# A change to a kernel

A Trainium2 kernel in Tile for eight cores. Each change is traced through the code before it is run; then its result is given, and at the end why.

## The inputs

From the reference program:

~~~python
D_MODEL = 1024
BATCH = 1
SEQ = 512
DEPTH = 2
CHUNK = 64
D_MIX = D_MODEL
CONV_CH = D_MIX // 4
CONV_WIDTH = 31
HEAD_DIM = 64
N_Q_HEADS = (D_MIX // 2) // HEAD_DIM
N_KV_HEADS = 2
Q_PER_KV = N_Q_HEADS // N_KV_HEADS
ATTN_WIDTH = N_Q_HEADS * HEAD_DIM
KV_WIDTH = N_KV_HEADS * HEAD_DIM
WINDOW = 128
WINDOW_CHUNKS = WINDOW // CHUNK
ROPE_THETA = 500000.0
ROPE_DIM = HEAD_DIM // 4
GMLP_WIDTH = D_MIX // 4
GMLP_HEADS = 4
GMLP_HEAD_DIM = GMLP_WIDTH // GMLP_HEADS
GMLP_BLOCK = 128
OFF_CONV = 0
OFF_Q = OFF_CONV + 2 * CONV_CH
OFF_K = OFF_Q + ATTN_WIDTH
OFF_V = OFF_K + KV_WIDTH
OFF_GMLP = OFF_V + KV_WIDTH
D_IN = OFF_GMLP + 2 * GMLP_WIDTH
N_EXPERTS = 16
N_GROUPS = 4
EXPERTS_PER_GROUP = N_EXPERTS // N_GROUPS
TOP_K = 2
D_EXPERT = D_MODEL // 2
LN_EPS = 1e-5
DN_ALPHA = (2 * DEPTH) ** 0.25
DN_BETA = (8 * DEPTH) ** -0.25
kernel_name = 'hybrid_conv_swa_gmlp_moe_block'
_drawn_inputs = setup_float32
def setup_float32(seed: int = 0) -> dict:
    key = jax.random.key(0)
    ks = jax.random.split(key, 24)
    f32 = jnp.float32
    def nrm(k, shape, scale):
        return jax.random.normal(k, shape, f32) * scale
    return {
        'x': nrm(ks[0], (BATCH, SEQ, D_MODEL), 1.0),
        'w_in': nrm(ks[1], (DEPTH, D_MODEL, D_IN), D_MODEL ** -0.5),
        'b_in': nrm(ks[2], (DEPTH, D_IN), 0.02),
        'conv_w': nrm(ks[3], (DEPTH, CONV_WIDTH, CONV_CH), CONV_WIDTH ** -0.5),
        'conv_b': nrm(ks[4], (DEPTH, CONV_CH), 0.02),
        'conv_ln_g': 1.0 + nrm(ks[5], (DEPTH, CONV_CH), 0.02),
        'conv_ln_b': nrm(ks[6], (DEPTH, CONV_CH), 0.02),
        'attn_sinks': nrm(ks[7], (DEPTH, N_Q_HEADS), 0.5),
        'gmlp_ln_g': 1.0 + nrm(ks[8], (DEPTH, GMLP_WIDTH), 0.02),
        'gmlp_ln_b': nrm(ks[9], (DEPTH, GMLP_WIDTH), 0.02),
        'gmlp_w_s': nrm(ks[10], (DEPTH, GMLP_HEADS, GMLP_BLOCK, GMLP_BLOCK), GMLP_BLOCK ** -0.5),
        'gmlp_b_s': 1.0 + nrm(ks[11], (DEPTH, GMLP_HEADS, GMLP_BLOCK), 0.02),
        'w_out': nrm(ks[12], (DEPTH, D_MIX, D_MODEL), (D_MIX ** -0.5) * DN_BETA),
        'b_out': nrm(ks[13], (DEPTH, D_MODEL), 0.02),
        'ln_mix_g': 1.0 + nrm(ks[14], (DEPTH, D_MODEL), 0.02),
        'ln_mix_b': nrm(ks[15], (DEPTH, D_MODEL), 0.02),
        'w_router': nrm(ks[16], (D_MODEL, N_EXPERTS), D_MODEL ** -0.5),
        'router_bias': nrm(ks[17], (N_EXPERTS,), 0.01),
        'exp_w_gate': nrm(ks[18], (DEPTH, N_EXPERTS, D_MODEL, D_EXPERT), D_MODEL ** -0.5),
        'exp_w_up': nrm(ks[19], (DEPTH, N_EXPERTS, D_MODEL, D_EXPERT), D_MODEL ** -0.5),
        'exp_w_down': nrm(ks[20], (DEPTH, N_EXPERTS, D_EXPERT, D_MODEL), (D_EXPERT ** -0.5) * DN_BETA),
        'ln_ffn_g': 1.0 + nrm(ks[21], (DEPTH, D_MODEL), 0.02),
        'ln_ffn_b': nrm(ks[22], (DEPTH, D_MODEL), 0.02),
    }
def setup_float32(seed=0):
    import zlib
    import numpy as np
    out = dict(_drawn_inputs(seed))
    spreads = {}
    factors = {'conv_b': 3.059,
     'conv_ln_g': 4.06,
     'conv_ln_b': 5.261,
     'attn_sinks': 29.626,
     'gmlp_ln_g': 5.831,
     'gmlp_ln_b': 7.469,
     'gmlp_b_s': 5.387}
    for name, (base, spread) in spreads.items():
        noise = np.random.default_rng([zlib.crc32(name.encode()), seed]).standard_normal(out[name].shape)
        drawn = base * np.exp(spread * noise) if base else spread * noise
        out[name] = __import__('jax').numpy.asarray(drawn.astype(out[name].dtype))
    for name, factor in factors.items():
        out[name] = (out[name] * factor).astype(out[name].dtype)
    return out
def setup_inputs():
    return {k: jnp.asarray(v).astype(jnp.bfloat16) for k, v in setup_float32(0).items()}
~~~

## The kernel

This version passes the check below. Parts that the changes do not touch are left out, as marked.

~~~python
import numpy as np
import ml_dtypes
from concourse import mybir
import concourse.bass as bass
BF = mybir.dt.bfloat16
F32 = mybir.dt.float32
FH = mybir.dt.float16
ACT = mybir.ActivationFunctionType
ALU = mybir.AluOpType
AX = mybir.AxisListType
RG = [list(range(8))]
ALPHA = 4.0 ** 0.25
EPS = 1e-5
ES = ("core_a", "core_b", "hbm")
def input_shard_spec():
    e = (None, ES, None, None)
    return {"exp_w_gate": e, "exp_w_up": e, "exp_w_down": e}
def _consts():
    p = np.arange(128)
    ident = np.eye(128, dtype=np.float32)
    swp = np.zeros((128, 128), np.float32)
    for m in range(128):
        d = m % 64
        if d < 8:
            swp[m + 8, m] = 1.0
        elif d < 16:
            swp[m - 8, m] = 1.0
    ustr = (p[:, None] < p[None, :]).astype(np.float32)
    iota = np.broadcast_to(np.arange(384)[None, :], (128, 384)).astype(np.float32)
    half = ((p[:, None] % 64 == p[None, :] % 64) / 1024.0).astype(np.float32)
    cb = np.concatenate([ident, swp, ustr, iota, half], axis=1).astype(np.float16)
    d = p % 64
    inv = np.power(np.float32(500000.0), -np.arange(8, dtype=np.float32) / np.float32(8.0))
    rope = np.zeros((8, 128, 770), np.float32)
    for c in range(8):
        own = 64 * c + np.arange(64)
        pos = np.concatenate([own, own, own, own, own - 64, own]).astype(np.float32)
        ang = pos[None, :] * inv[np.minimum(d, 15) % 8][:, None]
        rot = (d < 16)[:, None]
        rope[c, :, 0:384] = np.where(rot, np.cos(ang), 1.0)
        sgn = np.where(d < 8, -1.0, 1.0)[:, None]
        rope[c, :, 384:768] = np.where(rot, sgn * np.sin(ang), 0.0)
        rope[c, :, 768] = 1.0 if c > 0 else 0.0
        rope[c, :, 769] = float(c % 2)
    return cb, rope.astype(np.float16)
def kernel(tc, ins, outs):
    nc = tc.nc
    V, S, G, T, SP = nc.vector, nc.scalar, nc.gpsimd, nc.tensor, nc.sync
    pid = nc.partition_id()
# ... lines 50 to 57 left out
    with ExitStack() as st:
        cp = st.enter_context(tc.sbuf_pool(name="cp", bufs=1))
        wp = st.enter_context(tc.sbuf_pool(name="wp", bufs=1))
        ap_ = st.enter_context(tc.sbuf_pool(name="act", bufs=1))
        sm = st.enter_context(tc.sbuf_pool(name="sm", bufs=2))
        pp = st.enter_context(tc.psum_pool(name="pp", bufs=8))
        def ps(shape, dt=F32, name="ps"):
            return pp.tile(shape, dt, tag="ps", name=name)
        def mm(out, lhsT, rhs, start, stop, skip=False):
            return T.matmul(out, lhsT=lhsT, rhs=rhs, start=start, stop=stop, skip_group_check=skip)
        xown = ap_.tile([128, 512], BF, name="xown0")
        xprv = ap_.tile([128, 512], BF, name="xprv0")
# ... lines 70 to 72 left out
        cb = cp.tile([128, 896], FH, name="cb")
        SP.dma_start(out=cb[:], in_=cb_d[:, :])
        cw = cp.tile([31, 2, 256], BF, name="cw")
        S.dma_start(out=cw[:], in_=ins["conv_w"].rearrange("l k c -> k l c"))
        rows_bin = cp.tile([1, 2, 1792], BF, name="rows_bin")
        S.dma_start(out=rows_bin[:], in_=ins["b_in"][None, :, :])
        prm = cp.tile([12, 128], BF, name="prm")
        for i, nm in enumerate(("conv_ln_g", "conv_ln_b", "gmlp_ln_g")):
            S.dma_start(out=prm[i * 4:i * 4 + 4, :], in_=ins[nm].rearrange("l (c p) -> (l c) p", p=128))
        ident, swp, ustr = (cb[:, i * 128:i * 128 + 128] for i in range(3))
        iota = cb[:, 384:768]
        rope = cp.tile([128, 770], FH, name="rope")
        sink = cp.tile([128, 2, 4], BF, name="sink")
        rows_cb = cp.tile([1, 2, 256], BF, name="rows_cb")
        wsraw = ap_.tile([64, 8, 128], BF, name="wsraw", tag="big2")
        rows_bs = cp.tile([1, 8, 64], BF, name="rows_bs")
        glb = cp.tile([128, 2, 256], BF, name="glb")
        rows_bo = cp.tile([1, 2, 1024], BF, name="rows_bo")
        wr = cp.tile([128, 8, 16], BF, name="wr")
        rbias = cp.tile([64, 16], BF, name="rbias")
# ... lines 93 to 102 left out
        LNP = {}
        def load_ln(l):
            lnp = cp.tile([128, 4, 512], BF, name=f"lnp{l}")
            for i, nm in enumerate(("ln_mix_g", "ln_mix_b", "ln_ffn_g", "ln_ffn_b")):
                for h in range(2):
                    SP.dma_start(out=lnp[h * 64:h * 64 + 64, i, :], in_=ins[nm][l:l + 1, h * 512:h * 512 + 512].broadcast_to([64, 512]))
            LNP[l] = lnp
        def load_win(l, extra=(), gate=None):
            win = wp.tile([128, 8, 1792], BF, tag="win", name=f"win{l}")
# ... lines 112 to 114 left out
            for k in range(8):
                SP.dma_start(out=win[:, k], in_=ins["w_in"][l, k * 128:k * 128 + 128, :])
                if extra:
                    o, i = extra.pop(0)
                    SP.dma_start(out=o, in_=i)
            for o, i in extra:
                SP.dma_start(out=o, in_=i)
            return win
        def load_wo(l, gate=None):
            wo = wp.tile([128, 8, 1024], BF, tag="wo", name=f"wo{l}")
            if gate is not None:
                G.tensor_copy(wo[0:1, :, 0:1], gate.broadcast_to([1, 8, 1]))
            SP.dma_start(out=wo[:, 0:2], in_=ins["w_out"][l, 0:256].rearrange("(k p) f -> p k f", p=128))
            SP.dma_start(out=wo[:, 6:8], in_=ins["w_out"][l, 768:1024].rearrange("(k p) f -> p k f", p=128))
            for j in range(2):
                SP.dma_start(out=wo[j * 64:j * 64 + 64, 2:6], in_=ins["w_out"][l, 256 + j * 256:512 + j * 256].rearrange("(i p) f -> p i f", p=64))
            return wo
        EXPN = {"wg": ("exp_w_gate", 8, 512), "wu": ("exp_w_up", 8, 512), "wd": ("exp_w_down", 4, 1024)}
        def load_exp(l, which, gate=None):
            nm, kk, ff = EXPN[which]
            w = wp.tile([128, 2, kk, ff], BF, name=f"{nm}{l}", tag=nm)
            if gate is not None:
                G.tensor_copy(w[0:1, :, 0:kk:kk // 2, 0:1], gate.broadcast_to([1, 2, 2, 1]))
            for e in range(2):
                src = ins[nm][l, e].rearrange("(k p) f -> p k f", p=128)
                for q in range(2):
                    SP.dma_start(out=w[:, e, q * kk // 2:(q + 1) * kk // 2], in_=src[:, q * kk // 2:(q + 1) * kk // 2])
            return w
        win0 = load_win(0, small)
        W = {0: (win0, load_wo(0))}
        load_ln(0)
        SP.dma_start(out=wr[:], in_=ins["w_router"].rearrange("(k p) e -> p k e", p=128))
        SP.dma_start(out=rbias[:], in_=ins["router_bias"][None, :].broadcast_to([64, 16]))
        X = {0: {"wg": load_exp(0, "wg"), "wu": load_exp(0, "wu")}}
        identb = cp.tile([128, 128], BF, name="identb")
        V.tensor_copy(identb[:], ident)
        half = cp.tile([128, 128], F32, name="half")
        V.tensor_copy(half[:], cb[:, 768:896])
        onesr = cp.tile([1, 512], BF, name="onesr")
        V.memset(onesr[:], 1.0)
        onesh = cp.tile([128, 128], FH, name="onesh")
        V.memset(onesh[:], 1.0)
        RG8 = cp.tile([64, 8], F32, name="RG8")
        V.memset(RG8[:], -1e30)
        onesf = cp.tile([128, 1], F32, name="onesf")
        V.memset(onesf[:], 1.0 / 256.0)
        mhalf = cp.tile([128, 1], F32, name="mhalf")
        V.memset(mhalf[:], -0.5)
        epsr = cp.tile([1, 2], F32, name="epsr")
        V.memset(epsr[:, 0:1], 0.0)
        V.memset(epsr[:, 1:2], EPS)
        onesr32 = cp.tile([1, 128], F32, name="onesr32")
        V.memset(onesr32[:], 1.0)
        identf = cp.tile([64, 64], F32, name="identf")
        V.tensor_copy(identf[:], ident[0:64, 0:64])
        nsink = cp.tile([128, 2, 4], F32, name="nsink")
        V.tensor_scalar_mul(nsink[:], sink[:], -1.0)
        qbd = cp.tile([128, 4, 2, 64], FH, name="qbd")
        V.memset(qbd[:], 0.0)
        pt = ps([128, 12], BF, "prmT")
        T.transpose(pt[:], prm[:], identb[0:12, 0:12])
        prc = cp.tile([128, 12], F32, name="prc")
        V.tensor_scalar_mul(prc[:], pt[:], 0.5)
        pw = ps([128, 2, 2, 32], BF, "cwT")
        for l in range(2):
            for c in range(2):
                T.transpose(pw[:, l, c, 0:31], cw[:, l, c * 128:c * 128 + 128], identb[0:31, 0:31])
        cwT = cp.tile([128, 2, 2, 32], F32, name="cwT")
        V.tensor_scalar_mul(cwT[:, :, :, 0:31], pw[:, :, :, 0:31], 0.5)
        DIAG = {}
        def build_diag(l, after=(None, None, None)):
            dg = wp.tile([128, 2, 31, 128], BF, name=f"diag{l}", tag="diag")
            DIAG[l] = dg
            vi, si, gi = after
            for eng, ins_, lst in ((V, vi, range(0, 31)), (S, si, range(31, 49)), (G, gi, range(49, 62))):
                def emit():
                    for n in lst:
                        c, k = n // 31, n % 31
                        w = cwT[:, l, c, k:k + 1]
                        if eng is S:
                            S.activation(dg[:, c, k, :], identb[:], ACT.Copy, scale=w)
                        else:
                            eng.tensor_scalar(dg[:, c, k, :], identb[:], w, 1.0, op0=ALU.mult, op1=ALU.mult)
                if ins_ is None:
                    emit()
                else:
                    with tc.issue_after(ins_.ins):
                        emit()
        flags = cp.tile([128, 2], F32, name="flags")
        V.tensor_copy(flags[:], rope[:, 768:770])
        maskr = cp.tile([1, 4, 128], BF, name="maskr")
# ... lines 206 to 208 left out
        wsb = ap_.tile([64, 8, 128], BF, name="wsb", tag="big1")
        V.tensor_scalar_mul(wsb[:, :, 0:64], wsraw[:, :, 0:64], flags[0:64, 1:2])
        V.tensor_copy(wsb[:, :, 64:128], wsraw[:, :, bass.ds(par * 64, 64)])
        wT = cp.tile([128, 8, 64], BF, name="wT")
        gB = cp.tile([128, 2, 2, 64], F32, name="gB")
        def gmlp_setup(step):
            if step == 0:
                pws = ps([128, 8, 64], BF, "pws")
                for i in range(8):
                    T.transpose(pws[:, i, :], wsb[:, i, :], identb[0:64, 0:64])
                V.tensor_copy(wT[:], pws[:])
                return
            pgb = ps([128, 2, 2, 64], F32, "pgb")
            for l in range(2):
                for h in range(4):
                    o = pgb[(h % 2) * 64:(h % 2) * 64 + 64, l, h // 2, :]
                    mm(o, glb[:, l, h * 64:h * 64 + 64], wT[:, l * 4 + h, :], True, False, True)
                    mm(o, onesr[:, 0:64], rows_bs[:, l * 4 + h, :], False, True, True)
            V.tensor_scalar_mul(gB[:], pgb[:], 0.5)
        def transpose_x(xT, src, off, dt, idn):
            p = ps([128, 4, 2, 64], dt, "xTp")
            for k in range(4):
                T.transpose(p[:, k].rearrange("p a b -> p (a b)"), src[:, k * 128:k * 128 + 128], idn)
            V.tensor_copy(xT[:, 0:4, off:off + 64], p[:, :, 0, :])
            S.copy(xT[:, 4:8, off:off + 64], p[:, :, 1, :])
        def ln_tail(z, s2, n, l, gi, xo):
# ... lines 235 to 238 left out
            nv = sm.tile([128, 1], F32, name="nv")
            ms = sm.tile([128, 1], F32, name="ms")
            V.tensor_copy(ms[:], pst[:, 0:1])
            V.scalar_tensor_tensor(nv[:], ms[:], ms[:], pst[:, 1:2], op0=ALU.mult, op1=ALU.subtract, reverse1=True)
            rs = sm.tile([128, 1], F32, name="rs")
            G.tensor_tensor(rs[:], nv[:], mhalf[:], op=ALU.pow)
            V.scalar_tensor_tensor(z[:], z[:], ms[:], LNP[l][:, gi, :], op0=ALU.subtract, op1=ALU.mult)
            V.scalar_tensor_tensor(xo[:], z[:], rs[:], LNP[l][:, gi + 1, :], op0=ALU.mult, op1=ALU.add)
        def bcast(pairs, key, pat, sizes=None):
            with tc.collective(replica_groups=RG, shared_outs=[o for o, _ in pairs], sems=len(pairs)) as cc:
                incs = []
                for (o, i), s in zip(pairs, cc.sems):
                    incs.append(cc.remote_dma_broadcast_einops(o, i, remote_sem=s, sizes=sizes, **{key: pat}))
                for (o, i), s, n in zip(pairs, cc.sems, incs):
                    cc.wait_inc(s, n, acquire=[o])
        def mixing(l, xown, get_prv):
# ... lines 255 to 258 left out
            OWN, PRV, ALL, HAL = slice(64, 128), slice(0, 64), slice(0, 128), slice(32, 128)
            xT = ap_.tile([128, 8, 128], dt, name="xT", tag="xT")
# ... lines 261 to 267 left out
            C, K = True, False
            qcol = lambda i, j: slice(512 + (j * 4 + i) * 64, 576 + (j * 4 + i) * 64)
            g_q = [(qk[j * 64:j * 64 + 64, i * 64:i * 64 + 64], qcol(i, j), OWN, C) for i in range(4) for j in range(2)]
            g_u = [(uv[:, c * 64:c * 64 + 64], slice(1280 + c * 128, 1408 + c * 128), OWN, C) for c in range(2)]
            g_k = [(qk[:, 256:384], slice(1024, 1152), ALL, C)]
            g_ag = [(ag[:, i, 0:96], slice(i * 128, i * 128 + 128), HAL, C) for i in range(4)]
            g_gv = [(uv[:, 128:384], slice(1536, 1792), ALL, K)]
            g_v = [(vps[:], slice(1152, 1280), ALL, K)]
            def run(items, k, first=False, last=False):
                for n, (o, cs, ts, ch) in enumerate(items):
                    a, b = (rb[:, cs], onesr[:, ts]) if k < 0 else (win[:, k, cs], xT[:, k, ts])
                    if not ch:
                        a, b = b, a
                    mm(o, a, b, first and n == 0, last, True)
# ... lines 282 to 285 left out
            if l == 0:
                for k in range(8):
                    run(g_k + g_q + g_ag + g_gv + g_u + g_v, k, False, k == 7)
                    if k == 0:
                        build_diag(0)
                        diag = DIAG[0]
                    if k == 5:
                        gmlp_setup(0)
                    if k == 6:
                        gmlp_setup(1)
            else:
                for k in range(8):
                    run(g_q, k, False, k == 7)
                own = [
                    [(ag[:, i, 32:96], slice(i * 128, i * 128 + 128), OWN, C) for i in range(4)],
                    g_u + [(uv[64:128, 128:384], slice(1536, 1792), OWN, K)],
                    [(vps[64:128, :], slice(1152, 1280), OWN, K)],
                    [(qk[:, 320:384], slice(1024, 1152), OWN, C)],
                ]
                for it in own:
                    for k in range(8):
                        run(it, k, False, k == 7)
            qkq = ap_.tile([128, 256], FH, name="qkq", tag="qkq")
            S.copy(qkq[:], qk[:, 0:256])
            swq = ps([128, 256], F32, "swq")
            mm(swq[:], swp, qkq[:], True, True)
            t1 = ap_.tile([128, 256], FH, name="t1", tag="t1")
            V.tensor_tensor(t1[:], qkq[:], rope[:, 0:256], op=ALU.mult)
            t2 = ap_.tile([128, 256], FH, name="t2", tag="t2")
            V.tensor_tensor(t2[:], swq[:], rope[:, 384:640], op=ALU.mult)
            for j in range(2):
                sl = slice(j * 64, j * 64 + 64)
                V.tensor_tensor(qbd[sl, :, j, :], t1[sl].rearrange("p (i q) -> p i q", q=64), t2[sl].rearrange("p (i q) -> p i q", q=64), op=ALU.add)
            if l > 0:
                transpose_x(xT, get_prv(), 0, dt, idn)
# ... lines 321 to 329 left out
            qkk = ap_.tile([128, 128], FH, name="qkk", tag="qkk")
# ... lines 331 to 333 left out
            t1k = ap_.tile([128, 128], FH, name="t1k", tag="t1k")
            V.tensor_tensor(t1k[:], qkk[:], rope[:, 256:384], op=ALU.mult)
            t2k = ap_.tile([128, 128], FH, name="t2k", tag="t2k")
            V.tensor_tensor(t2k[:], swk[:], rope[:, 640:768], op=ALU.mult)
            kr = ap_.tile([128, 128], FH, name="kr", tag="kr")
            V.tensor_tensor(kr[:], t1k[:], t2k[:], op=ALU.add)
            th = ap_.tile([128, 2, 96], F32, name="th", tag="th")
            S.activation(th[:], ag[:, 2:4, 0:96], ACT.Tanh, scale=0.5)
            glu = ap_.tile([128, 2, 96], FH, name="glu", tag="glu")
            V.scalar_tensor_tensor(glu[:], th[:], 1.0, ag[:, 0:2, 0:96], op0=ALU.add, op1=ALU.mult)
            V.tensor_scalar_mul(glu[:, :, 0:32], glu[:, :, 0:32], flags[:, 0:1])
            vsb = ap_.tile([128, 128], FH, name="vsb", tag="vsb")
            S.copy(vsb[:], vps[:])
            sq = ap_.tile([128, 384], F32, name="sq", tag="sq")
            S.activation(sq[:], uv[:], ACT.Square, scale=0.044715 ** 0.5)
            V.scalar_tensor_tensor(sq[:], sq[:], 1.0, uv[:], op0=ALU.add, op1=ALU.mult)
            S.activation(sq[:], sq[:], ACT.Tanh, scale=0.7978845608028654)
            cat = ap_.tile([128, 8, 64], FH, name="cat", tag="cat")
            sc = ps([128, 4, 128], F32, "sc")
# ... lines 353 to 358 left out
                for k in range(31):
                    mm(cv[:, c, :], diag[:, c, k, :], glu[:, c, 2 + k:66 + k], False, k == 30, True)
            nmx = sm.tile([128, 4], F32, name="nmx")
            V.tensor_reduce(nmx[:], sc[:], axis=AX.X, op=ALU.max, negate=True)
            nm = sm.tile([128, 4], F32, name="nm")
            V.scalar_tensor_tensor(nm[:], nmx[:], 0.125, nsink[:, l, :], op0=ALU.mult, op1=ALU.min)
            uvs = ap_.tile([128, 384], F32, name="uvs", tag="uvs")
            V.scalar_tensor_tensor(uvs[:], sq[:], 1.0, uv[:], op0=ALU.add, op1=ALU.mult)
            g6 = sm.tile([128, 6], F32, name="g6")
            V.bn_stats(g6[:], uvs[:, 128:384])
            gmv = sm.tile([128, 2], F32, name="gmv")
            V.bn_aggr(gmv[:], g6[:])
            V.tensor_single_scalar(gmv[:, 1:2], gmv[:, 1:2], 4.0 * EPS, op=ALU.add)
            G.tensor_tensor(gmv[:, 1:2], gmv[:, 1:2], mhalf[:], op=ALU.pow)
            vh = ap_.tile([128, 256], FH, name="vh", tag="vh")
            V.tensor_scalar(vh[:], uvs[:, 128:384], gmv[:, 0:1], gmv[:, 1:2], op0=ALU.subtract, op1=ALU.mult)
            es = sm.tile([128, 4], F32, name="es")
            V.tensor_tensor(es[:], sink[:, l, :], nm[:], op=ALU.add)
            den = sm.tile([128, 4], F32, name="den")
            pr = ap_.tile([128, 4, 128], FH, name="pr", tag="pr")
            for i in range(4):
                S.activation(pr[:, i, :], sc[:, i, :], ACT.Exp, bias=nm[:, i:i + 1], scale=0.125, accum_out=den[:, i:i + 1])
            S.activation(es[:], es[:], ACT.Exp)
            cs = ap_.tile([128, 2, 2, 64], F32, name="cs", tag="cs")
            V.tensor_copy(cs[:, 0], cv[:])
            S.activation(cs[:, 1], cv[:], ACT.Square)
            cst = ps([64, 2], F32, "cst")
            mm(cst[:], onesr32[:, 0:64], epsr[:], True, False, True)
            for q in range(2):
                for c in range(2):
                    mm(cst[:, q:q + 1], cs[:, q, c, :], onesf[:, 0:1], False, c == 1, True)
            sv = ps([128, 2, 64], F32, "sv")
            for h in range(4):
                mm(sv[(h % 2) * 64:(h % 2) * 64 + 64, h // 2, :], vh[:, h * 64:h * 64 + 64], wT[:, l * 4 + h, :], True, True, True)
            gm = ap_.tile([128, 2, 64], F32, name="gm", tag="gm")
            for c in range(2):
                V.scalar_tensor_tensor(gm[:, c, :], sv[:, c, :], prc[:, 8 + l * 2 + c:9 + l * 2 + c], gB[:, l, c, :], op0=ALU.mult, op1=ALU.add)
            V.tensor_tensor(cat[:, 6:8, :], gm[:], uvs[:, 0:128].rearrange("p (c q) -> p c q", q=64), op=ALU.mult)
            V.tensor_tensor(den[:], den[:], es[:], op=ALU.add)
            V.reciprocal(den[:], den[:])
            for i in range(4):
                if i % 2 == 0:
                    V.tensor_scalar_mul(pr[:, i, :], pr[:, i, :], den[:, i:i + 1])
                else:
                    S.activation(pr[:, i, :], pr[:, i, :], ACT.Copy, scale=den[:, i:i + 1])
            cmr = sm.tile([64, 2], F32, name="cmr")
            V.tensor_copy(cmr[:, 0:1], cst[:, 0:1])
            cva = sm.tile([64, 1], F32, name="cva")
            V.scalar_tensor_tensor(cva[:], cmr[:, 0:1], cmr[:, 0:1], cst[:, 1:2], op0=ALU.mult, op1=ALU.subtract, reverse1=True)
            G.tensor_tensor(cmr[:, 1:2], cva[:], mhalf[0:64], op=ALU.pow)
            pT = ps([128, 4, 128], FH, "pT")
            for i in range(4):
                T.transpose(pT[:, i, :], pr[:, i, :], ident)
            pTs = ap_.tile([128, 4, 128], FH, name="pTs", tag="pTs")
            V.tensor_copy(pTs[:, 0:2], pT[:, 0:2])
            S.copy(pTs[:, 2:4], pT[:, 2:4])
            cbc = ps([128, 2, 64], F32, "cbc")
            for q in range(2):
                mm(cbc[:, q, :], cmr[:, q:q + 1].broadcast_to([64, 128]), identf[0:64, :], True, True, True)
            oT = ps([128, 4, 64], F32, "oT")
            for j in range(2):
                mm(oT[j * 64:j * 64 + 64], vsb[:, j * 64:j * 64 + 64], pTs[:, :, j * 64:j * 64 + 64], True, True, True)
            S.copy(cat[:, 2:6, :], oT[:])
            bc = lambda q: cbc[:, q:q + 1, :].broadcast_to([128, 2, 64])
            V.tensor_tensor(cs[:, 0], cs[:, 0], bc(0), op=ALU.subtract)
            V.tensor_tensor(cs[:, 0], cs[:, 0], bc(1), op=ALU.mult)
            for c in range(2):
                V.tensor_scalar(cs[:, 0, c, :], cs[:, 0, c, :], prc[:, l * 2 + c:l * 2 + c + 1], prc[:, 4 + l * 2 + c:5 + l * 2 + c], op0=ALU.mult, op1=ALU.add)
            S.activation(cs[:, 1], cs[:, 0], ACT.Tanh)
            V.scalar_tensor_tensor(cat[:, 0:2, :], cs[:, 1], 1.0, cs[:, 0], op0=ALU.add, op1=ALU.mult)
            mo = ps([128, 512], F32, "mo")
            for h in range(2):
                o = mo[h * 64:h * 64 + 64, :]
                mm(o, onesr[:, 0:64], rows_bo[:, l, h * 512:h * 512 + 512], True, False, True)
            ORD = (6, 7, 2, 3, 4, 5, 0, 1)
            for k in ORD:
                for h in range(2):
                    mm(mo[h * 64:h * 64 + 64, :], cat[:, k, :], wo[:, k, h * 512:h * 512 + 512], False, k == ORD[-1], True)
            z = ap_.tile([128, 512], F32, name="z", tag="z")
            s2 = sm.tile([128, 2, 2], F32, name="s2")
            zq = ap_.tile([128, 512], BF, tag="zq", name="zq")
            for c in range(2):
                sl = slice(c * 256, c * 256 + 256)
                V.scalar_tensor_tensor(z[:, sl], xown[:, sl], ALPHA, mo[:, sl], op0=ALU.mult, op1=ALU.add, accum_out=s2[:, c, 0:1])
                S.activation(zq[:, sl], z[:, sl], ACT.Square, accum_out=s2[:, c, 1:2])
            x1 = ap_.tile([128, 512], FH, name="x1", tag="x1")
            ln_tail(z, s2, 2, l, 0, x1)
            return x1
        def router(x1):
            xr = ap_.tile([128, 4, 128], FH, name="xr", tag="xr")
            p = ps([128, 4, 128], FH, "xrp")
            for k in range(4):
                T.transpose(p[:, k, :], x1[:, k * 128:k * 128 + 128], ident)
            S.copy(xr[:], p[:])
            lg = ps([64, 16], F32, "lg")
            for h in range(2):
                for k in range(4):
                    mm(lg[:], xr[:, k, h * 64:h * 64 + 64], wr[:, h * 4 + k, :], h + k == 0, h + k == 4)
            mx = sm.tile([64, 1], F32, name="rmx")
            V.tensor_reduce(mx[:], lg[:], axis=AX.X, op=ALU.max, negate=True)
            ex = sm.tile([64, 16], F32, name="rex")
            den = sm.tile([64, 1], F32, name="rden")
            S.activation(ex[:], lg[:], ACT.Exp, bias=mx[:], accum_out=den[:])
            V.reciprocal(den[:], den[:])
            sel = sm.tile([64, 4, 4], F32, name="sel")
            selv = sel[:].rearrange("p a b -> p (a b)")
            V.scalar_tensor_tensor(selv, ex[:], den[:], rbias[:], op0=ALU.mult, op1=ALU.add)
            pm = sm.tile([64, 2, 4, 2], F32, name="pm")
            V.tensor_tensor(pm[:, 0], sel[:, :, 0:4:2], sel[:, :, 1:4:2], op=ALU.max)
            V.tensor_tensor(pm[:, 1], sel[:, :, 0:4:2], sel[:, :, 1:4:2], op=ALU.add)
            t1 = sm.tile([64, 4], F32, name="rt1")
            V.tensor_tensor(t1[:], pm[:, 0, :, 0], pm[:, 0, :, 1], op=ALU.add)
            t2 = sm.tile([64, 4], F32, name="rt2")
# ... lines 472 to 474 left out
            g8 = sm.tile([64, 8], F32, name="g8")
            V.max(g8[:], gs8[:])
            gi = sm.tile([64, 8], mybir.dt.uint32, name="gi")
            V.max_index(gi[:], g8[:], gs8[:])
            gif = sm.tile([64, 1], F32, name="gif")
            V.tensor_copy(gif[:], gi[:, 0:1])
            pen = sm.tile([64, 4], F32, name="pen")
            V.tensor_scalar(pen[:], iota[0:64, 0:4], gif[:], -1e30, op0=ALU.not_equal, op1=ALU.mult)
            mk = sm.tile([64, 4, 4], F32, name="mk")
            V.tensor_tensor(mk[:], sel[:], pen[:, :, None].broadcast_to([64, 4, 4]), op=ALU.add)
            mkv = mk[:].rearrange("p a b -> p (a b)")
            e8 = sm.tile([64, 8], F32, name="e8")
            V.max(e8[:], mkv)
            ei = sm.tile([64, 8], mybir.dt.uint32, name="ei")
            V.max_index(ei[:], e8[:], mkv)
            eif = sm.tile([64, 2], F32, name="eif")
            V.tensor_copy(eif[:], ei[:, 0:2])
            ma = sm.tile([64, 16], F32, name="ma")
            V.tensor_scalar(ma[:], iota[0:64, 0:16], eif[:, 0:1], None, op0=ALU.is_equal)
            V.scalar_tensor_tensor(ma[:], iota[0:64, 0:16], eif[:, 1:2], ma[:], op0=ALU.is_equal, op1=ALU.add)
            gt = sm.tile([64, 16], F32, name="gt")
            sg = sm.tile([64, 1], F32, name="sg")
            V.scalar_tensor_tensor(gt[:], ma[:], 1.0, ex[:], op0=ALU.mult, op1=ALU.mult, accum_out=sg[:])
            V.reciprocal(sg[:], sg[:])
            V.tensor_scalar_mul(gt[:], gt[:], sg[:])
            return gt
        def moe(l, x1):
            wg, wu = X[l]["wg"], X[l]["wu"]
            xall = ap_.tile([128, 4, 1024], FH, name="xall", tag="big1")
            bcast([(xall[:, :, h * 512:h * 512 + 512], x1[h * 64:h * 64 + 64, :]) for h in range(2)], "repeat", "R (j p) f -> S (R p) j f", dict(p=16))
            gt = router(x1)
            gall = ap_.tile([128, 4, 16], F32, name="gall", tag="gall")
            bcast([(gall[:], gt[:])], "repeat", "R (j p) f -> S (R p) j f", dict(p=16))
            if l == 0:
                X[0]["wd"] = load_exp(0, "wd", gall[0:1, 0, 15:16])
                g1 = gall[0:1, 0:1, 15:16]
                win1 = load_win(1, (), g1)
                W[1] = (win1, load_wo(1, g1))
                load_ln(1)
            wd = X[l]["wd"]
            gsel = sm.tile([128, 2, 4], F32, name="gsel")
            V.tensor_copy(gsel[:].rearrange("p e j -> p j e"), gall[:, :, bass.ds(pid * 2, 2)])
            mk = sm.tile([128, 2, 4], FH, name="mkb")
            V.tensor_single_scalar(mk[:, 0], gsel[:, 0], 0.0, op=ALU.is_gt)
            V.tensor_scalar(mk[:, 1], gsel[:, 1], 0.0, -1.0, op0=ALU.is_gt, op1=ALU.mult)
            pos = ps([128, 2, 4], F32, "pos")
            mm(pos[:], ustr, mk[:], True, False, True)
            for s in range(1, 4):
                mm(pos[:, :, s:4], onesh[:], mk[:, :, 0:4 - s], False, s == 3, True)
            ghl = sm.tile([128, 2, 4, 2], FH, name="ghl")
            G.tensor_copy(ghl[:, :, :, 0], gsel[:])
            gi = G.tensor_tensor(ghl[:, :, :, 1], gsel[:], ghl[:, :, :, 0], op=ALU.subtract)
            pm = sm.tile([128, 2, 4], F32, name="posm")
            V.tensor_scalar(pm[:, 0], mk[:, 0], -4096.0, 4096.0, op0=ALU.mult, op1=ALU.add)
            V.tensor_scalar(pm[:, 1], mk[:, 1], 4096.0, 4479.0, op0=ALU.mult, op1=ALU.add)
            V.tensor_tensor(pm[:], pm[:], pos[:], op=ALU.add)
            P = ap_.tile([128, 4, 384], FH, name="P", tag="P")
            for j in range(4):
                for e in range(2):
                    V.tensor_scalar(P[:, j, e * 192:e * 192 + 192], iota[:, e * 192:e * 192 + 192], pm[:, e, j:j + 1], None, op0=ALU.is_equal)
            xg = ap_.tile([128, 8, 384], FH, name="xg", tag="xg")
            for m in range(8):
                p = ps([128, 384], F32, "xgp")
                for j in range(4):
                    mm(p[:], xall[:, j, m * 128:m * 128 + 128], P[:, j, :], j == 0, j == 3)
                if m % 2 == 0:
                    si = S.copy(xg[:, m, :], p[:])
                else:
                    vi = V.tensor_copy(xg[:, m, :], p[:])
            PT = ap_.tile([128, 3, 4, 128], FH, name="PT", tag="PT")
            for t in range(3):
                ptp = ps([128, 4, 128], FH, "ptp")
                for j in range(4):
                    T.transpose(ptp[:, j, :], P[:, j, t * 128:t * 128 + 128], ident)
                if t == 1:
                    S.copy(PT[:, t], ptp[:])
                else:
                    V.tensor_copy(PT[:, t], ptp[:])
            gsp = ps([128, 3, 2], F32, "gsp")
            for (t, lo, hi, c0, e) in ((0, 0, 128, 0, 0), (1, 0, 64, 128, 0), (1, 64, 128, 192, 1), (2, 0, 128, 256, 1)):
                for j in range(4):
                    mm(gsp[lo:hi, t, :], P[:, j, c0:c0 + hi - lo], ghl[:, e, j, :], j == 0, j == 3, True)
            gsl = sm.tile([128, 3], F32, name="gsl")
            V.tensor_reduce(gsl[:], gsp[:], axis=AX.X, op=ALU.add)
            V.tensor_scalar_mul(gsl[:], gsl[:], 0.5)
            he = ap_.tile([128, 2, 4, 192], FH, name="he", tag="he")
            for e in range(2):
                for fh in range(2):
                    pg = ps([128, 2, 192], F32, "pg")
                    pu = ps([128, 2, 192], F32, "pu")
                    for (pt_, w) in ((pg, wg), (pu, wu)):
                        for fi in range(2):
                            f = fh * 2 + fi
                            for k in range(8):
                                mm(pt_[:, fi, :], w[:, e, k, f * 128:f * 128 + 128], xg[:, k, e * 192:e * 192 + 192], k == 0, k == 7)
                    tt = ap_.tile([128, 2, 192], F32, name="tt", tag="tt")
                    S.activation(tt[:], pg[:], ACT.Tanh, scale=0.5)
                    V.scalar_tensor_tensor(tt[:], tt[:], 1.0, pg[:], op0=ALU.add, op1=ALU.mult)
                    V.tensor_tensor(he[:, e, fh * 2:fh * 2 + 2], tt[:], pu[:], op=ALU.mult)
            if l == 0:
                build_diag(1, (vi, si, gi))
            yg = ap_.tile([128, 3, 1024], FH, name="yg", tag="yg")
            for t in (0, 1, 2):
                for h in range(2):
                    p = ps([128, 512], F32, "ygp")
                    for f in range(4):
                        rhs = [wd[:, e, f, h * 512:h * 512 + 512] for e in range(2)]
                        if t == 0:
                            mm(p[:], he[:, 0, f, 0:128], rhs[0], f == 0, f == 3)
                        elif t == 2:
                            mm(p[:], he[:, 1, f, 64:192], rhs[1], f == 0, f == 3)
                        else:
                            mm(p[0:64], he[:, 0, f, 128:192], rhs[0], f == 0, f == 3, True)
                            mm(p[64:128], he[:, 1, f, 0:64], rhs[1], f == 0, f == 3, True)
                    if h == 0:
                        S.activation(yg[:, t, 0:512], p[:], ACT.Copy, scale=gsl[:, t:t + 1])
                    else:
                        V.tensor_scalar_mul(yg[:, t, 512:1024], p[:], gsl[:, t:t + 1])
            ysb = ap_.tile([128, 4, 1024], FH, name="ysb", tag="big1")
            rr = ap_.tile([128, 8, 512], FH, name="rr", tag="big2")
            z = ap_.tile([128, 512], F32, name="z", tag="z")
            zq = ap_.tile([128, 512], BF, tag="zq", name="zq")
            s2 = sm.tile([128, 2, 2], F32, name="s2")
            PIECES = [(h, c) for h in range(2) for c in range(2)]
            for h, c in PIECES:
                o0 = h * 512 + c * 256
                for j2 in range(2):
                    p = ps([128, 2, 256], F32, "yp")
                    for ji in range(2):
                        for t in range(3):
                            mm(p[:, ji, :], PT[:, t, j2 * 2 + ji, :], yg[:, t, o0:o0 + 256], t == 0, t == 2)
                    if j2 == 0:
                        S.copy(ysb[:, j2 * 2:j2 * 2 + 2, o0:o0 + 256], p[:])
                    else:
                        V.tensor_copy(ysb[:, j2 * 2:j2 * 2 + 2, o0:o0 + 256], p[:])
            bcast([(rr[h * 64:h * 64 + 64, :, c * 256:c * 256 + 256], ysb[:, :, h * 512 + c * 256:h * 512 + c * 256 + 256]) for h, c in PIECES], "rearrange", "R (S p) j f -> S (j p) R f", dict(p=16))
# ... lines 611 to 613 left out
            for h, c in PIECES:
                sl, cl = slice(h * 64, h * 64 + 64), slice(c * 256, c * 256 + 256)
                for R in range(8):
                    mm(fs[h][sl, cl], ident[sl, sl], rr[sl, R, cl], R == 0, R == 7, True)
                V.scalar_tensor_tensor(z[sl, cl], x1[sl, cl], ALPHA, fs[h][sl, cl], op0=ALU.mult, op1=ALU.add, accum_out=s2[sl, c, 0:1])
                S.activation(zq[sl, cl], z[sl, cl], ACT.Square, accum_out=s2[sl, c, 1:2])
            x2 = ap_.tile([128, 512], FH if l == 0 else BF, name="x2", tag="x2")
            ln_tail(z, s2, 2, l, 2, x2)
# ... lines 622 to 625 left out
        xa2 = ap_.tile([128, 8, 512], FH, name="xa2", tag="big2")
# ... lines 627 to 629 left out
        def get_prv():
            xp2 = ap_.tile([128, 512], FH, name="xp2")
            V.tensor_copy(xp2[:], xa2[:, bass.ds(prv, 1), :].rearrange("p o f -> p (o f)"))
            return xp2
        x1 = mixing(1, x2, get_prv)
        x2 = moe(1, x1)
        xa3 = ap_.tile([128, 8, 512], BF, name="xa3", tag="big2")
# ... lines 637 to 641 left out
~~~

## The check

Each version is built for the chip and then run in the instruction-level simulator with its race detector on. The run must end, and the outputs must be finite and agree with the reference within bounds. A version can fail by a data race, a semaphore race, a deadlock, NaN or inf, wrong values, a read of memory that it has not written, or a refusal by the build. The simulator fills memory that was never written with NaN and refuses most reads of bytes that still belong to an earlier tile. Tile gives a tile its slot at its first write; tiles of one tag take their slots in the order in which the code first writes them, while other ready work may be reordered; a deadlock over slots is found when the kernel is built. The race detector takes semaphore waits and drains, with what follows from them, as order. Queue order serves between TensorE's matmuls and transposes, except in the row-tile case below; on another engine it does not order a compute instruction's write after an earlier compute instruction's read, whatever the distance. It also counts as data races, when nothing orders them, two engines on one PSUM bank and 32-partition quadrant, reads included; two matmuls from different row tiles of one tiling mode into one bank and quadrant; and two Pool instructions in which different Q7 cores both read or both write the same 16 partitions, the cores being counted from each operand's start partition. A wait on an engine's compute instruction covers its earlier compute instructions. Most reads of SBUF or PSUM bytes last written under another tensor's name are refused, padding included.

## Change 1, to the kernel above

~~~diff
--- before.py
+++ after.py
@@ -13,8 +13,7 @@
 EPS = 1e-5
 ES = ("core_a", "core_b", "hbm")
 def input_shard_spec():
-    e = (None, ES, None, None)
-    return {"exp_w_gate": e, "exp_w_up": e, "exp_w_down": e}
+    return {}
 def _consts():
     p = np.arange(128)
     ident = np.eye(128, dtype=np.float32)
@@ -136,7 +135,7 @@
             if gate is not None:
                 G.tensor_copy(w[0:1, :, 0:kk:kk // 2, 0:1], gate.broadcast_to([1, 2, 2, 1]))
             for e in range(2):
-                src = ins[nm][l, e].rearrange("(k p) f -> p k f", p=128)
+                src = ins[nm][l, bass.ds(pid + 8 * e, 1)].rearrange("o (k p) f -> p (o k) f", p=128)
                 for q in range(2):
                     SP.dma_start(out=w[:, e, q * kk // 2:(q + 1) * kk // 2], in_=src[:, q * kk // 2:(q + 1) * kk // 2])
             return w
@@ -154,6 +153,13 @@
         V.memset(onesr[:], 1.0)
         onesh = cp.tile([128, 128], FH, name="onesh")
         V.memset(onesh[:], 1.0)
+        he = cp.tile([128, 2, 4, 192], FH, name="he")
+        V.memset(he[:], 0.0)
+        tt = cp.tile([128, 2, 192], F32, name="tt")
+        V.memset(tt[:], 0.0)
+        for _ in range(8):
+            z0 = ps([128, 512], F32, "z0")
+            V.memset(z0[:], 0.0)
         RG8 = cp.tile([64, 8], F32, name="RG8")
         V.memset(RG8[:], -1e30)
         onesf = cp.tile([128, 1], F32, name="onesf")
@@ -291,8 +297,6 @@
                         diag = DIAG[0]
                     if k == 5:
                         gmlp_setup(0)
-                    if k == 6:
-                        gmlp_setup(1)
             else:
                 for k in range(8):
                     run(g_q, k, False, k == 7)
@@ -387,6 +391,8 @@
             for q in range(2):
                 for c in range(2):
                     mm(cst[:, q:q + 1], cs[:, q, c, :], onesf[:, 0:1], False, c == 1, True)
+            if l == 0:
+                gmlp_setup(1)
             sv = ps([128, 2, 64], F32, "sv")
             for h in range(4):
                 mm(sv[(h % 2) * 64:(h % 2) * 64 + 64, h // 2, :], vh[:, h * 64:h * 64 + 64], wT[:, l * 4 + h, :], True, True, True)
@@ -513,10 +519,15 @@
                 load_ln(1)
             wd = X[l]["wd"]
             gsel = sm.tile([128, 2, 4], F32, name="gsel")
-            V.tensor_copy(gsel[:].rearrange("p e j -> p j e"), gall[:, :, bass.ds(pid * 2, 2)])
+            for e in range(2):
+                V.tensor_copy(gsel[:, e, :], gall[:, :, bass.ds(pid + 8 * e, 1)].rearrange("p j o -> p (j o)"))
             mk = sm.tile([128, 2, 4], FH, name="mkb")
-            V.tensor_single_scalar(mk[:, 0], gsel[:, 0], 0.0, op=ALU.is_gt)
-            V.tensor_scalar(mk[:, 1], gsel[:, 1], 0.0, -1.0, op0=ALU.is_gt, op1=ALU.mult)
+            V.tensor_single_scalar(mk[:], gsel[:], 0.0, op=ALU.is_gt)
+            cnt = ps([1, 2], F32, "cnt")
+            for j in range(4):
+                mm(cnt[:], onesh[:, 0:1], mk[:, :, j], j == 0, j == 3)
+            cnti = sm.tile([1, 2], mybir.dt.int32, name="cnti")
+            V.tensor_scalar(cnti[:], cnt[:], 1.0, 192.0, op0=ALU.max, op1=ALU.min)
             pos = ps([128, 2, 4], F32, "pos")
             mm(pos[:], ustr, mk[:], True, False, True)
             for s in range(1, 4):
@@ -525,39 +536,57 @@
             G.tensor_copy(ghl[:, :, :, 0], gsel[:])
             gi = G.tensor_tensor(ghl[:, :, :, 1], gsel[:], ghl[:, :, :, 0], op=ALU.subtract)
             pm = sm.tile([128, 2, 4], F32, name="posm")
-            V.tensor_scalar(pm[:, 0], mk[:, 0], -4096.0, 4096.0, op0=ALU.mult, op1=ALU.add)
-            V.tensor_scalar(pm[:, 1], mk[:, 1], 4096.0, 4479.0, op0=ALU.mult, op1=ALU.add)
+            V.tensor_scalar(pm[:], mk[:], -4096.0, 4096.0, op0=ALU.mult, op1=ALU.add)
             V.tensor_tensor(pm[:], pm[:], pos[:], op=ALU.add)
-            P = ap_.tile([128, 4, 384], FH, name="P", tag="P")
+            P = ap_.tile([128, 4, 384], BF, name="P", tag="P")
             for j in range(4):
                 for e in range(2):
-                    V.tensor_scalar(P[:, j, e * 192:e * 192 + 192], iota[:, e * 192:e * 192 + 192], pm[:, e, j:j + 1], None, op0=ALU.is_equal)
-            xg = ap_.tile([128, 8, 384], FH, name="xg", tag="xg")
+                    V.tensor_scalar(P[:, j, e * 192:e * 192 + 192], iota[:, 0:192], pm[:, e, j:j + 1], None, op0=ALU.is_equal)
+            SHR = {}
+            for eng, et in ((T, mybir.EngineType.PE), (S, mybir.EngineType.Activation), (V, mybir.EngineType.DVE)):
+                regs = []
+                for e in range(2):
+                    n = eng.value_load(cnti[0:1, e:e + 1], min_val=1, max_val=192)
+                    sr = eng.shape_register(e)
+                    if eng is T:
+                        eng.move_shape([sr], [[(1, n)]])
+                    else:
+                        eng.move_shape([sr], [[(1, n), (192, 2)]])
+                    regs.append(sr)
+                SHR[et] = regs
+            sPE, sACT, sDVE = (SHR[t] for t in (mybir.EngineType.PE, mybir.EngineType.Activation, mybir.EngineType.DVE))
+            xg = ap_.tile([128, 8, 384], BF, name="xg", tag="xg")
             for m in range(8):
                 p = ps([128, 384], F32, "xgp")
-                for j in range(4):
-                    mm(p[:], xall[:, j, m * 128:m * 128 + 128], P[:, j, :], j == 0, j == 3)
+                for e in range(2):
+                    ec = slice(e * 192, e * 192 + 192)
+                    for j in range(4):
+                        mm(p[:, ec].shape_from_register(sPE[e]), xall[:, j, m * 128:m * 128 + 128], P[:, j, ec].shape_from_register(sPE[e]), j == 0, j == 3, True)
                 if m % 2 == 0:
                     si = S.copy(xg[:, m, :], p[:])
                 else:
                     vi = V.tensor_copy(xg[:, m, :], p[:])
-            PT = ap_.tile([128, 3, 4, 128], FH, name="PT", tag="PT")
+            PT = ap_.tile([128, 3, 4, 128], BF, name="PT", tag="PT")
             for t in range(3):
-                ptp = ps([128, 4, 128], FH, "ptp")
+                ptp = ps([128, 4, 128], BF, "ptp")
                 for j in range(4):
-                    T.transpose(ptp[:, j, :], P[:, j, t * 128:t * 128 + 128], ident)
+                    if t == 1:
+                        for e in range(2):
+                            T.transpose(ptp[e * 64:e * 64 + 64, j, :], P[:, j, e * 192 + 128:e * 192 + 192], identb[:])
+                    else:
+                        c0 = 0 if t == 0 else 192
+                        T.transpose(ptp[:, j, :], P[:, j, c0:c0 + 128], identb[:])
                 if t == 1:
                     S.copy(PT[:, t], ptp[:])
                 else:
                     V.tensor_copy(PT[:, t], ptp[:])
             gsp = ps([128, 3, 2], F32, "gsp")
-            for (t, lo, hi, c0, e) in ((0, 0, 128, 0, 0), (1, 0, 64, 128, 0), (1, 64, 128, 192, 1), (2, 0, 128, 256, 1)):
+            for (t, lo, hi, c0, e) in ((0, 0, 128, 0, 0), (1, 0, 64, 128, 0), (1, 64, 128, 320, 1), (2, 0, 128, 192, 1)):
                 for j in range(4):
                     mm(gsp[lo:hi, t, :], P[:, j, c0:c0 + hi - lo], ghl[:, e, j, :], j == 0, j == 3, True)
             gsl = sm.tile([128, 3], F32, name="gsl")
             V.tensor_reduce(gsl[:], gsp[:], axis=AX.X, op=ALU.add)
             V.tensor_scalar_mul(gsl[:], gsl[:], 0.5)
-            he = ap_.tile([128, 2, 4, 192], FH, name="he", tag="he")
             for e in range(2):
                 for fh in range(2):
                     pg = ps([128, 2, 192], F32, "pg")
@@ -566,11 +595,12 @@
                         for fi in range(2):
                             f = fh * 2 + fi
                             for k in range(8):
-                                mm(pt_[:, fi, :], w[:, e, k, f * 128:f * 128 + 128], xg[:, k, e * 192:e * 192 + 192], k == 0, k == 7)
-                    tt = ap_.tile([128, 2, 192], F32, name="tt", tag="tt")
-                    S.activation(tt[:], pg[:], ACT.Tanh, scale=0.5)
+                                mm(pt_[:, fi, :].shape_from_register(sPE[e]), w[:, e, k, f * 128:f * 128 + 128], xg[:, k, e * 192:e * 192 + 192].shape_from_register(sPE[e]), k == 0, k == 7, True)
+                    S.activation(tt[:].shape_from_register(sACT[e]), pg[:].shape_from_register(sACT[e]), ACT.Tanh, scale=0.5)
                     V.scalar_tensor_tensor(tt[:], tt[:], 1.0, pg[:], op0=ALU.add, op1=ALU.mult)
-                    V.tensor_tensor(he[:, e, fh * 2:fh * 2 + 2], tt[:], pu[:], op=ALU.mult)
+                    hr = ap_.tile([128, 2, 192], FH, name="hr", tag="hr")
+                    V.tensor_tensor(hr[:], tt[:], pu[:], op=ALU.mult)
+                    V.tensor_copy(he[:, e, fh * 2:fh * 2 + 2].shape_from_register(sDVE[e]), hr[:].shape_from_register(sDVE[e]))
             if l == 0:
                 build_diag(1, (vi, si, gi))
             yg = ap_.tile([128, 3, 1024], FH, name="yg", tag="yg")
@@ -582,10 +612,10 @@
                         if t == 0:
                             mm(p[:], he[:, 0, f, 0:128], rhs[0], f == 0, f == 3)
                         elif t == 2:
-                            mm(p[:], he[:, 1, f, 64:192], rhs[1], f == 0, f == 3)
+                            mm(p[:], he[:, 1, f, 0:128], rhs[1], f == 0, f == 3)
                         else:
                             mm(p[0:64], he[:, 0, f, 128:192], rhs[0], f == 0, f == 3, True)
-                            mm(p[64:128], he[:, 1, f, 0:64], rhs[1], f == 0, f == 3, True)
+                            mm(p[64:128], he[:, 1, f, 128:192], rhs[1], f == 0, f == 3, True)
                     if h == 0:
                         S.activation(yg[:, t, 0:512], p[:], ACT.Copy, scale=gsl[:, t:t + 1])
                     else:
~~~

### Trace

1. The hunks in order.
- `input_shard_spec` returns `{}`, so the expert tensors are no longer split.
- `load_exp` indexes `bass.ds(pid + 8 * e, 1)` in DRAM.
- Setup: `he` and `tt` become `cp` tiles, zeroed once. Eight `z0` PSUM tiles of tag `ps`, 2 KiB each, are zeroed.
- `gmlp_setup(1)` moves from trip k = 6 to after `cst`, still at l = 0.
- `gsel` is read at columns pid and pid + 8. `mk` is 0/1 for both experts. New `cnt` (PSUM) and `cnti` (int32).
- `pm` takes one formula; `P`, `xg`, `PT`, `ptp` become bf16; both halves of `P` count from 0.
- Shape registers on PE, ACT and DVE. The `xgp`, `pg` and `pu` matmuls, the tanh and a final copy into `he` take lengths from them.
- `ptp`, `gsp` and the `ygp` column ranges follow the new layout; `hr` is new, 768 bytes per partition.

2. Do the expert numbers agree? Core 3 loads experts 3 and 11 and reads `gall[:, :, bass.ds(pid + 8 * e, 1)]`, also 3 and 11. Core 0 has 0 and 8, core 7 has 7 and 15: all 16 are covered once. The final sum over `R` does not depend on which core holds which expert. The source `"o (k p) f -> p (o k) f"` with o = 1 gives [128, 8, 512], and [128, 4, 1024] for `wd`, the same shapes as before. The weights match the gates.

3. Does moving `gmlp_setup(1)` leave a read before a write? It writes `gB` through `pgb`, and its inputs are `glb`, `wT` and `rows_bs`. `wT` comes from step 0, still at k = 5. The first reader of `gB` is `gm`, after `sv`, below the new call. At l = 1 `gB` is already filled. For slots, `pgb` is first written between `cst` and `sv`; its only reader is `V.tensor_scalar_mul(gB[:], pgb[:], 0.5)`, which waits only on its matmuls. `cv` has its two readers above. No cycle shows there.

4. Do the positions come out right? `ustr` gives the exclusive prefix within a column of tokens, and `onesh` adds earlier columns for s = 1, 2, 3. With `mk` = 1, `pm` = 0 + pos; with `mk` = 0, `pm` = 4096 + pos, beyond `iota[:, 0:192]`. So expert e's tokens fill columns e * 192 up to its count. `cnt` sums four [128, 2] slices of `mk` through a [128, 1] column of ones: output [1, 2], all sums exact in fp32. `cnti` is clamped to 1..192 and written to SBUF by VectorE, which may read PSUM. There are 512 tokens with two experts each over 16 experts, 64 per expert on average.

5. The later layout: `P` columns 0:128 go to t = 0, 128:192 and 320:384 to the halves of t = 1, 192:320 to t = 2. `gsp` uses c0 = 0, 128, 320, 192, matching. `ygp` takes `he[:, 1, f, 0:128]` for t = 2 and 128:192 for the upper half of t = 1, matching. The transposes have bf16 input, identity and output. In `he`, columns past the count hold zero, or at l = 1 finite layer-0 values. `gsl` is 0 there, because no `P` entry is set, so `yg` is 0. Arithmetically the design holds as long as everything read is finite and readable.

6. Which bytes of `xgp` are written? The matmul writes
`p[:, ec].shape_from_register(sPE[e])`
with `eng.move_shape([sr], [[(1, n)]])`. Take counts n = 64 and 70 as an example. For m = 0 the four j trips write columns 0:64, then 192:262. The first_mm of e = 1 clears only bits in the bank, after group e = 0 has ended, so the sums themselves survive, as the Trainium skill's PSUM page says (bits, not data). Columns 64:192 and 262:384 of this `p` are written by nothing.
The reader is `S.copy(xg[:, m, :], p[:])` at m even and `V.tensor_copy(xg[:, m, :], p[:])` at m odd: all 384 columns, with no register shape.

7. Do the `z0` memsets cover the gap? They write each bank once at setup under the name `z0`. After that the slots go to `prmT`, `cwT`, `xTp`, `qk`, `sc`, `mo`, `lg`, `pos` and others. So at m = 0 columns 64:192 of the slot were last written as `z0` or as some later tile, never as `xgp`. For m = 7 a slot may have held an earlier `xgp`, but that is another tile too. The check refuses most reads of bytes last written under another tensor's name, and the zeros do not change whose bytes they are. The memsets prevent only NaN fill.

8. Could the gap be empty? That needs n = 192 for both experts on the core. Over eight cores that is 16 × 192 = 3072 assignments, whereas the tokens make only 1024, so some expert has n below 192 on every run. On at least one core the copy at m = 0 reads foreign bytes.

9. The same pattern at `pg` and `pu`: the matmuls write n columns per fi, the tanh reads n columns, but `V.scalar_tensor_tensor(tt[:], tt[:], 1.0, pg[:], ...)` and `V.tensor_tensor(hr[:], tt[:], pu[:], ...)` read all 192 × 2. `tt` is a permanent tile, zeroed under its own name, so its tail is its own. `pg` and `pu` are fresh PSUM slots, so their tails are foreign as well. These come after `xgp`.

10. Remaining places. `he` gets `V.tensor_copy` with `[(1, n), (192, 2)]`, source and destination sharing the shape, and both are written beforehand. Matmuls of fp16 `xall` with bf16 `P` mix two 16-bit types, for which the Trainium skill gives no prohibition. How the builder treats `shape_register`, `move_shape` and `value_load` is not visible in the printed lines. `hr` adds 768 bytes while `he` and `tt` only change pool, so growth is small. Parts of `load_win`, `ln_tail`, `router` and `moe` are left out and are not leaned on.

11. Weighing. Numbers, indices and slots agree. The first fault is the full-width evacuation of `xgp` in layer 0's `moe`, certain by count on at least one core whatever the schedule: the tail columns still belong to an earlier PSUM tile. The `pg` and `pu` reads follow. A build refusal over the register shapes is possible but nothing printed supports it. The forecast is a refused read of another tile's bytes.

Verdict before the run: it reads memory that it has not written, or goes out of bounds (chance of passing: 14 in 100).

### Result

The version read memory that it had not written, or went out of bounds.

~~~text
concourse.bass_interp.WorkerFailure: Worker process crashed during simulation: 1 (exit code 1), 2 (exit code 1), 3 (exit code 1), 4 (exit code 1), 5 (exit code 1), 6 (exit code 1), 7 (exit code 1), 8 (exit code 1)
Worker 1 raised RuntimeError: Attempt to read data for psum tensor xgp_952 (id: 34) accessed memory that's potentially conflicting with
- uv_270 (line 64, id: 15)
- oT_682 (line 64, id: 27)
~~~

## Trying a fix

Steps 6, 7 and 9 found it: `xgp_952` is evacuated over 384 columns, beyond the register-length matmuls; its tails still belong to `uv_270` (384 columns) and `oT_682` (256). Each `xgp`, `pg` and `pu` must own its tail, so each is zeroed under its own name before its matmuls.

~~~diff
--- before.py
+++ after.py
@@ -559,4 +559,5 @@
             for m in range(8):
                 p = ps([128, 384], F32, "xgp")
+                V.memset(p[:], 0.0)
                 for e in range(2):
                     ec = slice(e * 192, e * 192 + 192)
@@ -592,4 +593,6 @@
                     pg = ps([128, 2, 192], F32, "pg")
                     pu = ps([128, 2, 192], F32, "pu")
+                    V.memset(pg[:], 0.0)
+                    V.memset(pu[:], 0.0)
                     for (pt_, w) in ((pg, wg), (pu, wu)):
                         for fi in range(2):
~~~

Every full-width read now meets bytes written under its own tile's name: matmul sums up to the count, zeros beyond. Each group's first matmul overwrites, so the zeros add nothing, and clearing bits leaves data alone. No space is added; the slots' first writes move to VectorE in the same code order. What remains is a fault hidden behind this read, in the register shapes or the bf16 rounding, and that keeps the chance moderate. Chance of passing: 66 in 100.

The patched version passed the check.

The run confirms that `xgp` can be read in full once it is zeroed under its own name, and that the check finds no further fault in the patched version on these inputs; no run tested the `pg` and `pu` memsets alone, and the patched version was not run on a chip. The patch gives every tail its own zeros, which only quiets the check: the columns past each count are used by nothing that reaches the output, so the results are the same with or without the zeros. It keeps the register lengths, but adds full-width VectorE writes that the matmuls must wait for. The `z0` memsets stay and could likely go. The width that the cause gives for `uv_270` rests on a left-out allocation, though `uv[:, 128:384]` supports it.

## Why change 1 failed

The deciding rule, that most reads of bytes last written under another tensor's name are refused, comes from the check and the message. The previously passing kernel had the same full copies, but its matmuls wrote all 384 columns.

By the code only the checker objects. The `xg` matmuls read n columns and the final copy into `he` moves n columns, so stale tails reach no result. The failing version was not run on a chip.

The trace in hindsight. The forecast was right, and for the right cause: steps 6 to 8 decided it, and their column ranges and counts hold.

Step 3 is false in "its inputs are `glb`, `wT` and `rows_bs`": `onesr` is a fourth, but it is written at setup, so the conclusion stands.

The message settles whose bytes were met, and that the build accepted the register shapes left open in step 10. The second fault of step 9, `pg` and `pu`, was never reached; the patched version still reads both in full, but zeroes them first. Step 7 lists `qk`, whose allocation is on left-out lines, but no deciding step rested on such lines.

To carry over. When a matmul's output length becomes a runtime register, check that every reader of that PSUM tile is cut to the same length, or that the tile is first written in full under its own name. Zeroing the banks once under another tile's name does not make the tail readable to this checker.
